# A change to a kernel

A Trainium2 kernel in Tile for eight cores. Each change is traced through the code before it is run; then its result is given, and at the end why.

## The inputs

From the reference program:

~~~python
D_MODEL = 2048
BATCH = 1
SEQ = 512
DEPTH = 1
D_MIX = D_MODEL
NSA_HEADS = 16
NSA_KV_GROUPS = 4
NSA_REP = NSA_HEADS // NSA_KV_GROUPS
HEAD_DIM = 64
NSA_WIDTH = NSA_HEADS * HEAD_DIM
GMLP_WIDTH = D_MIX - NSA_WIDTH
GMLP_GROUPS = 8
GMLP_GROUP_DIM = GMLP_WIDTH // GMLP_GROUPS
GMLP_CHUNK = 128
CMP_BLOCK = 32
CMP_STRIDE = 16
CMP_HIDDEN = 256
SEL_BLOCK = 64
SEL_TOPK = 16
WINDOW = 512
Q_BLOCK = 128
N_BRANCH = 3
Q_COLS = NSA_WIDTH
KV_COLS = NSA_KV_GROUPS * HEAD_DIM
GATE_COLS = NSA_HEADS * N_BRANCH
IN_COLS = Q_COLS + 6 * KV_COLS + GATE_COLS + 2 * GMLP_WIDTH
D_FF = 5632
CONV_WIDTH = 3
NORM_EPS = 1e-6
LN_EPS = 1e-5
NEG_BIG = -1e30
SEL_BIG = 1e9
kernel_name = "hybrid_nsa_gmlp_convffn"
_drawn_inputs = setup_float32
def setup_float32(seed: int = 0) -> dict:
    key = jax.random.key(0)
    ks = jax.random.split(key, 18)
    f32 = jnp.float32
    nrm = lambda k, shape, s: jax.random.normal(k, shape, f32) * s
    return {
        "x": nrm(ks[0], (BATCH, SEQ, D_MODEL), 1.0),
        "attn_norm_w": 1.0 + nrm(ks[1], (D_MODEL,), 0.02),
        "w_in": nrm(ks[2], (D_MODEL, IN_COLS), D_MODEL ** -0.5),
        "q_norm_w": 1.0 + nrm(ks[3], (HEAD_DIM,), 0.02),
        "k_norm_w": 1.0 + nrm(ks[4], (N_BRANCH, HEAD_DIM), 0.02),
        "cmp_pos": nrm(ks[5], (2, CMP_BLOCK, HEAD_DIM), 0.1),
        "cmp_w1": nrm(ks[6], (2, CMP_BLOCK * HEAD_DIM, CMP_HIDDEN), (CMP_BLOCK * HEAD_DIM) ** -0.5),
        "cmp_w2": nrm(ks[7], (2, CMP_HIDDEN, HEAD_DIM), CMP_HIDDEN ** -0.5),
        "gmlp_ln_w": 1.0 + nrm(ks[8], (GMLP_WIDTH,), 0.02),
        "gmlp_ln_b": nrm(ks[9], (GMLP_WIDTH,), 0.02),
        "spatial_w": nrm(ks[10], (GMLP_GROUPS, GMLP_CHUNK, GMLP_CHUNK), 0.5 * GMLP_CHUNK ** -0.5),
        "spatial_b": 1.0 + nrm(ks[11], (GMLP_GROUPS, GMLP_CHUNK), 0.1),
        "w_out": nrm(ks[12], (D_MIX, D_MODEL), D_MIX ** -0.5),
        "ffn_norm_w": 1.0 + nrm(ks[13], (D_MODEL,), 0.02),
        "w_up": nrm(ks[14], (D_MODEL, 2 * D_FF), D_MODEL ** -0.5),
        "conv_w": nrm(ks[15], (CONV_WIDTH, 2 * D_FF), CONV_WIDTH ** -0.5),
        "conv_b": nrm(ks[16], (2 * D_FF,), 0.02),
        "w_down": nrm(ks[17], (D_FF, D_MODEL), D_FF ** -0.5),
    }
def setup_float32(seed=0):
    import zlib
    import numpy as np
    out = dict(_drawn_inputs(seed))
    spreads = {}
    factors = {'attn_norm_w': 4.316,
     'q_norm_w': 8.0,
     'k_norm_w': 8.0,
     'gmlp_ln_w': 8.0,
     'gmlp_ln_b': 8.0,
     'ffn_norm_w': 4.065,
     'conv_b': 4.262}
    for name, (base, spread) in spreads.items():
        noise = np.random.default_rng([zlib.crc32(name.encode()), seed]).standard_normal(out[name].shape)
        drawn = base * np.exp(spread * noise) if base else spread * noise
        out[name] = jnp.asarray(drawn.astype(out[name].dtype))
    for name, factor in factors.items():
        out[name] = (out[name] * factor).astype(out[name].dtype)
    return out
def setup_inputs():
    return {k: jnp.asarray(v).astype(jnp.bfloat16) for k, v in setup_float32(0).items()}
~~~

## The kernel

This version passes the check below. Parts that the changes do not touch are left out, as marked.

~~~python
import numpy as np
import concourse.bass as bass
from concourse import mybir
AF = mybir.ActivationFunctionType
ALU = mybir.AluOpType
AX = mybir.AxisListType
BF = mybir.dt.bfloat16
F16 = mybir.dt.float16
F32 = mybir.dt.float32
EIGHT = ("core_a", "core_b", "hbm")
NEG = -1e30
C_G = (2.0 / np.pi) ** 0.5
def input_shard_spec():
    return {
        "w_out": (None, EIGHT),
        "w_down": (None, EIGHT),
        "spatial_w": (EIGHT, None, None),
        "spatial_b": (EIGHT, None),
        "gmlp_ln_w": (EIGHT,),
        "gmlp_ln_b": (EIGHT,),
        "ffn_norm_w": (EIGHT,),
    }
def _consts():
# ... lines 24 to 26 left out
    ident = np.eye(128, dtype=np.float32)
    mask_t = np.where(p[:, None] <= p[None, :], 0.0, NEG)
    tri = np.zeros((128, 512))
    tri[:, 384:] = np.where(p[None, :] <= p[:, None], 0.0, NEG)
    n = np.arange(32)
    t = np.arange(512)
    ok = (16 * n[None, :] + 31 <= t[:, None]) & (n[None, :] < 31)
    tc_ = np.where(ok, 0.0, NEG).reshape(4, 128, 32).transpose(1, 0, 2).reshape(128, 128)
    mct = np.full((128, 512), NEG)
# ... lines 36 to 49 left out
    s2 = (sl - s1.astype(np.float32)).astype(np.float16)
    qrows = np.repeat(np.stack([s1, s2], 1)[:, :, None], 512, axis=2)
    qrows = qrows.reshape(32, 512).astype(np.float16)
    par = np.stack([np.full((2, 128), v) for v in ([[0], [1]], [[1], [0]])]).astype(bf)
    pair = (p[:, None] % 64 == p[None, :] % 64).astype(np.float32)
    qrows = qrows.reshape(8, 2, 2, 512).transpose(0, 2, 1, 3).reshape(16, 1024)
    return pair, par, cb, ident.astype(np.float16), ident, krows, qrows
def kernel(tc, ins, outs):
    nc = tc.nc
    V, S, G, PE, SP = nc.vector, nc.scalar, nc.gpsimd, nc.tensor, nc.sync
# ... lines 60 to 65 left out
    ):
        def T(pool, shape, dt, name, **kw):
            return pool.tile(shape, dt, name=name, **kw)
        def PA(shape, dt=F32, tag="A"):
            ctr[0] += 1
            tot = 512 if dt == F32 else 1024
            t = ps.tile([128, tot], dt, name=f"ps{ctr[0]}", tag=tag)
            v = t[:, : int(np.prod(shape[1:]))]
            if len(shape) == 3:
                v = v.rearrange("p (a b) -> p a b", a=shape[1])
            if len(shape) == 4:
                v = v.rearrange("p (a b c) -> p a b c", a=shape[1], b=shape[2])
            return v
        def W(shape, dt, name, bufs=2, pool=None):
            ctr[0] += 1
            return (pool or wk).tile(shape, dt, name=f"{name}_{ctr[0]}", tag=name, bufs=bufs)
        mix = T(per, [128, 8, 4, 256], BF, "mix")
        mixA = [mix[:, :, 0], mix[:, :, 1]]
        mixB = [mix[:, :, 2], mix[:, :, 3]]
        x1g = [T(per, [128, 8, 2, 256], BF, f"x1g{h}") for h in range(2)]
        lng = T(per, [128, 8, 8], F32, "lng")
        ssg = [T(per, [128, 8, 2], F32, f"ssg{h}") for h in range(2)]
        ag0t = T(per, [128, 8, 3, 256], BF, "ag0")
        ag1t = [T(per, [128, 8, 2, 256], BF, f"ag1{h}") for h in range(2)]
        ag2t = T(per, [64, 8, 256], BF, "ag2")
        ag0f = ag0t[:].rearrange("p r t c -> p (r t c)").bitcast(F16)
        kvg = [ag0f[:, h * 2048 : h * 2048 + 2048].rearrange("p (r c) -> p r c", r=8) for h in range(2)]
        ag1f = ag1t[0][:].rearrange("p r t c -> p (r t c)").bitcast(F16)
        ccg = ag1f[0:64, 0:768].rearrange("p (r c) -> p r c", r=8)
        ag0 = [ag0t[:], mix[:, :, 0:3]]
        ag1 = [t[:] for t in ag1t]
        ag2 = [ag2t[:], mix[0:64, :, 3]]
        shared = [mix] + x1g + [lng] + ssg + [ag0t] + ag1t + [ag2t]
        cc_cm = tc.collective(
            replica_groups=[list(range(8))], shared_outs=[t[:] for t in shared], sems=24
        )
        cc = cc_cm.__enter__()
        sem = iter(cc.sems)
        def bcast(dst, src, pat):
            s = next(sem)
            inc = cc.remote_dma_broadcast_einops(dst, src, remote_sem=s, repeat=pat)
            return lambda: cc.wait_inc(s, inc, acquire=[dst])
        ET = mybir.EngineType
        ms = tc.manual_schedule(engines={ET.PE, ET.Activation, ET.DVE, ET.Pool, ET.SP})
        ms.__enter__()
        wo = T(per, [128, 16, 256], BF, "wo")
        wu1 = T(per, [128, 16, 768], BF, "wu1")
# ... lines 113 to 118 left out
        vr2 = T(per, [128, 128], BF, "vr2")
        vc1 = T(per, [128, 64], F32, "vc1")
        vc2 = T(per, [128, 64], F32, "vc2")
        identb, mask_t = cb[:, 0:128], cb[:, 128:256]
# ... lines 123 to 137 left out
        QA = T(wk, [128, 2, 512], F16, "QA")
        QB = T(wk, [128, 2, 512], F16, "QB")
        KS = T(wk, [128, 512], F16, "KS")
        KW = T(wk, [128, 512], F16, "KW")
        KC = T(wk, [128, 128], F16, "KC")
        xs = T(per, [128, 4, 256], BF, "xs")
        early_cm = tc.sbuf_pool(name="early", bufs=1)
        early = early_cm.__enter__()
# ... lines 146 to 148 left out
        sb_bc = T(early, [128, 128], BF, "sb_bc")
        wi = T(early, [128, 16, 582], BF, "wi")
        w1 = T(early, [128, 16, 256], BF, "w1")
        xTs = [
            x1g[i][:].rearrange("p r t c -> p (r t c)").bitcast(F16).rearrange("p (t k) -> p t k", k=8) for i in range(2)
        ]
        xo = T(early, [128, 1024], BF, "xo")
        xoT = [T(early, [128, 64, 8], F16, f"xoT{i}") for i in range(2)]
        pair = T(early, [128, 128], F32, "pair")
        wz = T(early, [128, 256], BF, "wz")
        def ld(dst, src):
            SP.dma_start(out=dst, in_=src)
        def wi_load(lo, off, n):
            ld(wi[:, :, lo : lo + n], win[:, :, bass.ds(off, n)])
        half_neg = T(per, [128, 8], F32, "half_neg")
        V.memset(wz[:], 0.0)
        V.memset(half_neg[:], -0.5)
        for i in range(2):
            ld(xo[64 * i : 64 * i + 64, :], x[0, bass.ds(pid * 64, 64), 1024 * i : 1024 * i + 1024])
        S.dma_start(out=id16[:], in_=d_i16[:, :])
        S.dma_start(out=vr1[0:16, :], in_=ins["attn_norm_w"].rearrange("(r c) -> r c", c=128))
        S.dma_start(out=pair[:], in_=d_pair[:, :])
        S.dma_start(out=vr1[35:36, :], in_=ins["gmlp_ln_w"].rearrange("(o d) -> o d", o=1))
        wact = T(per, [128, 1], BF, "wact")
        S.activation(wact[:], wz[:, 0:1], AF.Square)
        V.memset(QA[64:128], 0.0)
        V.memset(QB[0:64], 0.0)
        V.memset(KC[0:64, :], 0.0)
        V.memset(ones32[:], 1.0)
        V.memset(onesb[:], 1.0)
        gpid = G.partition_id()
        gpar = gpid % 2
        G.dma_start(
            out=vr1[16:32, :], in_=ins["cmp_pos"].rearrange("i (c l) d -> (i c) (l d)", l=2)[bass.ds(gpar * 16, 16), :]
        )
        for i in range(2):
            cs = slice(64 * i, 64 * i + 64)
# ... lines 186 to 193 left out
        def gate(ap):
            ld(scr[0:1, ntok[0] : ntok[0] + 1], ap if ap.dtype == BF else ap.bitcast(BF)[:, 0:1])
            ntok[0] += 1
        scr = T(per, [128, 64], BF, "scr")
        ntok = [0]
        last = []
        def bulk(dst, src):
            if len(last) >= 2:
                prev = last.pop(0)
                ld(scr[0:1, ntok[0] : ntok[0] + 1], prev)
                ntok[0] += 1
            ld(dst, src)
            d2 = dst[0:1]
            while len(d2.shape) > 2:
                d2 = d2[:, 0]
            last.append(d2[:, 0:1])
        def loads2():
            wi_load(192, pid * 128, 128)
            wi_load(320, pid * 6 + 2560, 6)
            ld(KS[64:128, :], d_kr[:, 0:512])
            ld(KW[0:64, :], d_kr[:, 512:1024])
            for k in range(0, 16, 8):
                ld(w1[:, k : k + 8], ins["cmp_w1"].rearrange("i (c p) n -> p i c n", p=128)[:, bass.ds(par, 1), k : k + 8])
            ld(w2[:], ins["cmp_w2"].rearrange("i (c p) n -> p i c n", p=128)[:, bass.ds(par, 1)])
            ld(KC[64:128, :], d_kr[:, 1024:1152])
            ld(cb[:], d_b[:, :])
            ld(QA[67:69], d_qr[bass.ds(pid * 2, 2), :].rearrange("s (a c) -> s a c", a=2))
            ld(QB[3:5], d_qr[bass.ds(pid * 2, 2), :].rearrange("s (a c) -> s a c", a=2))
        def loads2b():
            for k in range(0, 16, 8):
                ld(wi[:, k : k + 8, 326:454], win[:, k : k + 8, bass.ds(pid * 128 + 3632, 128)])
            ld(spw[:], ins["spatial_w"][0])
            ld(lnb_bc[:], ins["gmlp_ln_b"][:].partition_broadcast(128))
            ld(sb_bc[:], ins["spatial_b"].rearrange("o d -> (o d)").partition_broadcast(128))
            for k in range(0, 16, 8):
                ld(wi[:, k : k + 8, 454:582], win[:, k : k + 8, bass.ds(pid * 128 + 2608, 128)])
        wor = ins["w_out"].rearrange("(k p) n -> p k n", p=128)
        wup = ins["w_up"].rearrange("(k p) n -> p k n", p=128)
        def loads3():
            for q in (2, 3, 0, 1):
                bulk(wo[:, q * 4 : q * 4 + 4], wor[:, q * 4 : q * 4 + 4])
            ld(xs[:], x[0].rearrange("(b p) n -> p b n", p=128)[:, :, bass.ds(pid * 256, 256)])
            for q in range(4):
                for half in range(2):
                    bulk(
                        wu1[:, q * 4 : q * 4 + 4, half * 384 : half * 384 + 384],
                        wup[:, q * 4 : q * 4 + 4, bass.ds(pid * 704 + 5632 * half, 384)],
                    )
            late_small()
        def late_small():
            for half in range(2):
                o = pid * 704 + 5632 * half
                for w in range(3):
                    a = ins["conv_w"][w][bass.ds(o, 640)].rearrange("(r c) -> r c", c=128)
                    ld(vr2[w * 10 + half * 5 : w * 10 + half * 5 + 5, :], a)
                cs = slice(64 * half, 64 * half + 64)
                ld(vr2[30:33, cs], ins["conv_w"][:, bass.ds(o + 640, 64)])
                ld(vr2[33 + half * 5 : 38 + half * 5, :], ins["conv_b"][bass.ds(o, 640)].rearrange("(r c) -> r c", c=128))
                ld(vr2[43:44, cs], ins["conv_b"][bass.ds(o + 640, 64)].rearrange("(o c) -> o c", o=1))
            ld(id32[:], d_i32[:, :])
        def rsqrt(dst, ss, eps):
            n = ss.shape[-1]
            m_ = W([128, 8], F32, "rs", 4)
            V.tensor_scalar(m_[:, 0:n], ss, eps, None, ALU.add)
            G.tensor_tensor(dst, m_[:, 0:n], half_neg[:, 0:n], ALU.pow)
        CX = T(early, [128, 512], F16, "CX")
        VT = T(wk, [128, 4, 2, 65], F16, "VT")
        V.memset(VT[:], 1.0)
        VC = T(wk, [128, 65], F16, "VC")
        V.memset(VC[:], 0.0)
        V.memset(VC[0:32, 64:65], 1.0)
        uT = T(wk, [128, 512], F16, "uT")
# ... lines 266 to 284 left out
        def warm(n):
            p_ = PA([128, 512], tag="A")
            for _ in range(n):
                PE.matmul(p_[:, 0:256], wz[:, 0:128], wz[:], start=True, stop=True)
# ... lines 289 to 335 left out
        def blk_x(b, k):
            return xTs[k // 8][:, b * 128 : b * 128 + 128, k % 8]
        def proj_x(b, lo, hi):
            if lo == 0:
                pxs[b] = PA([128, 192])
            for k in range(lo, hi):
                PE.matmul(pxs[b], blk_x(b, k), wi[:, k, 0:192], start=k == 0, stop=k == 15)
        def proj_q(h):
            p_ = PA([128, 2, 134], tag="B")
            pqs[h] = p_
            for i in range(2):
                for k in range(16):
                    PE.matmul(p_[:, i], blk_x(2 * h + i, k), wi[:, k, 192:326], start=k == 0, stop=k == 15)
        def diags(r):
            out_ = []
            for i in range(4):
                t = W([128, 128], F16, "qkd", 8, early)
                V.tensor_scalar(t[:], id16[:], r[:, i : i + 1], None, ALU.mult)
                out_.append(t)
            return out_
        def stats(srcs):
            sq = W([128, 2, 128], BF, "qksq", 2, early)
            if len(srcs) == 1:
                S.activation(sq[:], srcs[0], AF.Square)
            else:
                for i, s_ in enumerate(srcs):
                    S.activation(sq[:, i], s_, AF.Square)
            ss_ = W([128, 4], F32, "qkss")
            V.tensor_reduce(ss_[:], sq[:].rearrange("p b (a d) -> p (b a) d", d=64), AX.X, ALU.add)
            r = W([128, 4], F32, "qkr")
            rsqrt(r[:], ss_[:], 64e-6)
            return r
        st_ = {}
        def cx1(h):
            r = stats([pxs[2 * h + i][:, 0:128] for i in range(2)])
            tx = W([128, 2, 128], F16, "tokx", 2, early)
            tcx = W([128, 2, 128], F16, "tokc", 2, early)
            for i in range(2):
                p_ = pxs[2 * h + i]
                S.copy(tx[:, i], p_[:, 0:128])
                V.tensor_copy(
                    tcx[:, i].rearrange("p (o d) -> p o d", o=2), p_[:, 128:192].unsqueeze(1).broadcast_to((128, 2, 64))
                )
            st_["x", h] = (r, tx, tcx)
        def cx2(h):
            r, tx, tcx = st_["x", h]
            d = diags(r)
            pk = PA([128, 4, 128], tag="B")
            for x_ in range(2):
                for i in range(2):
                    PE.matmul(pk[:, 2 * x_ + i], tx[:, i], d[2 * i + x_][:], start=True, stop=True)
            pc = PA([128, 2, 128], tag="B")
            for i in range(2):
                PE.matmul(pc[:, i], tcx[:, i], id16[:], start=True, stop=True)
            st_["x2", h] = (pk, pc)
        def cx3(h):
            pk, pc = st_["x2", h]
            hs = slice(h * 256, h * 256 + 256)
            S.copy(CX[:, hs], pc.rearrange("p b t -> p (b t)"))
            kp = W([128, 2, 128], F32, "kp", 2, early)
            for x_ in range(2):
                rows = slice(64 * x_, 64 * x_ + 64)
                V.tensor_scalar(kp[rows], pk[rows, 2 * x_ : 2 * x_ + 2], kcol[rows, 0:1], None, ALU.mult)
            for i in range(2):
                V.scalar_tensor_tensor(
                    pay[:, 2 * h + i], pxs[2 * h + i][:, 0:128], vc1[:, 36:37], kp[:, i], ALU.mult, ALU.add
                )
        def cq1(h):
            p_ = pqs[h]
            r = stats([p_[:, :, 0:128]])
            S.copy(tokq[h][:, :, 64:192], p_[:, :, 0:128])
            S.activation(gat[:, 2 * h : 2 * h + 2], p_[:, :, 128:134], AF.Tanh, scale=0.5)
            st_["q", h] = r
        def cq2(h):
            d = diags(st_["q", h])
            tq = tokq[h]
            pa = PA([128, 2, 2, 128], tag="B")
            pb = PA([128, 2, 2, 128], tag="B")
            for a in range(2):
                for i in range(2):
                    PE.matmul(pa[:, a, i], tq[:, i, 64 + 64 * a : 192 + 64 * a], d[2 * i + a][:], start=True, stop=True)
            for a in range(2):
                for i in range(2):
                    PE.matmul(pb[:, a, i], tq[:, i, 64 * a : 128 + 64 * a], d[2 * i + a][:], start=True, stop=True)
            hs = slice(h * 256, h * 256 + 256)
            S.activation(QA[0:64, :, hs], pa[0:64].rearrange("p a i t -> p a (i t)"), AF.Copy, scale=qw8_t[0:64, 0:1])
            V.tensor_scalar(
                QB[64:128, :, hs], pb[64:128].rearrange("p a i t -> p a (i t)"), qw8_t[64:128, 0:1], None, ALU.mult
            )
        def kv_in(h):
            hs = slice(h * 256, h * 256 + 256)
            S.copy(KS[0:64, hs], kvg[h][0:64, bass.ds(vslot, 1), :].rearrange("p o c -> p (o c)"))
            S.copy(KW[64:128, hs], kvg[h][64:128, bass.ds(vslot, 1), :].rearrange("p o c -> p (o c)"))
            S.copy(
                VT[:, 2 * h : 2 * h + 2, :, 0:64],
                kvg[h][:, bass.ds(vslot + 1, 1), :].rearrange("p o (b a d) -> p (o b) a d", b=2, a=2),
            )
        def gates():
            g = gat[:].rearrange("p b c -> p (b c)")
            G.tensor_scalar(g, g, 0.5, 0.5, ALU.mult, ALU.add)
        def proj_v(b):
            p_ = PA([128, 128])
            for k in range(16):
                PE.matmul(p_, blk_x(b, k), wi[:, k, 326:454], start=k == 0, stop=k == 15)
            S.activation(vg[:, b], p_, AF.Gelu_apprx_tanh, accum_out=lns[:, b, 0:1])
            j_ = W([128, 128], BF, "vsq", 2, early)
            S.activation(j_[:], vg[:, b], AF.Square, accum_out=lns[:, b, 1:2])
        ups_ = {}
        def proj_u():
            p_ = PA([128, 512])
            for k in range(16):
                PE.matmul(p_, wi[:, k, 454:582], xTs[k // 8][:, :, k % 8], start=k == 0, stop=k == 15)
            ups_["u"] = p_
        def post_u():
            p_ = ups_["u"]
            t = W([128, 512], F32, "gel", 1, early)
            S.activation(t[:], p_, AF.Square)
            V.tensor_scalar(t[:], t[:], C_G * 0.044715, C_G, ALU.mult, ALU.add)
            V.tensor_tensor(t[:], t[:], p_, ALU.mult)
            S.activation(t[:], t[:], AF.Tanh)
            V.scalar_tensor_tensor(uT[:], t[:], 1.0, p_, ALU.add, ALU.mult)
        def compress0():
            nn = 31
            blk = W([128, 16, 32], F16, "blk", 1, early)
            st_["blk"] = blk
            for half in range(2):
                rows = slice(64 * half, 64 * half + 64)
                ap = CX[rows, :].rearrange("p (n c l) -> p n c l", c=8, l=2)
                for ch in range(2):
                    G.tensor_tensor(
                        blk[rows, ch * 8 : ch * 8 + 8, 0:nn],
                        ap[:, ch : ch + nn, :, half].rearrange("p n c -> p c n"),
                        vc1[rows, 16 + 8 * ch : 24 + 8 * ch].unsqueeze(2).broadcast_to((64, 8, nn)),
                        ALU.add,
                    )
        def compress():
            nn = 31
            blk = st_["blk"]
            ph = PA([128, 2, 32], tag="B")
            st_["ph"] = ph
            for ct in range(2):
                for c in range(16):
                    PE.matmul(
                        ph[:, ct, 0:nn], w1[:, c, ct * 128 : ct * 128 + 128], blk[:, c, 0:nn],
                        start=c == 0, stop=c == 15,
                    )
        def compress1():
            S.activation(hidT[:, :, 0:31], st_["ph"][:, :, 0:31], AF.Gelu_apprx_tanh)
        def compress2():
            pk = PA([128, 64], tag="B")
            for ct in range(2):
                PE.matmul(pk, hidT[:, ct, :], w2[:, ct], start=ct == 0, stop=ct == 1)
            V.tensor_copy(kct[:, 0:64], pk)
            V.tensor_copy(kcx[0:32, 32:96], pk[0:32, :])
            j_ = W([128, 64], F32, "kcj", 1, early)
            ss = W([128, 1], F32, "kcss")
            S.activation(j_[:], pk, AF.Square, accum_out=ss[:])
            r = W([128, 1], F32, "kcr")
            rsqrt(r[:], ss[:], 64e-6)
            st_["c"] = r
        def compress3():
            r = st_["c"]
            d = W([128, 128], F16, "qkd", 8, early)
            V.tensor_scalar(d[:], id16[:], r[:, 0:1], None, ALU.mult)
            pt = PA([128, 128], tag="B")
            PE.matmul(pt, kct[:], d[:], start=True, stop=True)
            V.tensor_scalar(kcx[0:64, 0:32], pt[0:64, 0:32], vc1[0:64, 34:35], 8.0, ALU.mult, ALU.mult)
        def cc_in():
            S.copy(KC[0:64, 0:32], ccg[:, bass.ds(vslot, 1), 0:32].rearrange("p o c -> p (o c)"))
            S.copy(VC[0:32, 0:64], ccg[0:32, bass.ds(vslot + 1, 1), 32:96].rearrange("p o c -> p (o c)"))
        oT = [T(wk, [128, 256], BF, f"oT{h}") for h in range(2)]
        KQ = ((KS, QA), (KW, QB))
        def att_s(h, heads=(0, 1)):
            for a in heads:
                for i in range(2):
                    b = 2 * h + i
                    bs = slice(b * 128, b * 128 + 128)
                    nk = (b + 1) * 128
                    for br, (K, Q) in enumerate(KQ):
                        p_ = PA([128, 512], tag="B")
                        PE.matmul(p_[:, 0:nk], Q[:, a, bs], K[:, 0:nk], start=True, stop=True)
                        j_ = W([128, 512], BF, "sj", 3, early)
                        V.tensor_tensor_reduce(
                            out=j_[:, 0:nk], in0=p_[:, 0:nk], in1=trim[:, 512 - nk : 512], op0=ALU.add, op1=ALU.max,
                            scale=1.0, scalar=-3e38, accum_out=mx[h][:, a, i, br : br + 1],
                        )
        def att_sc(h):
            p_ = PA([128, 4, 32], tag="B")
            for a in range(2):
                for i in range(2):
                    b = 2 * h + i
                    bs = slice(b * 128, b * 128 + 128)
                    PE.matmul(p_[:, 2 * a + i], QA[:, a, bs], KC[:, 0:32], start=True, stop=True)
            t = W([128, 4, 32], F32, "scm", 2, early)
            tm = tcm[:, h * 64 : h * 64 + 64]
            for a in range(2):
                V.tensor_tensor(
                    t[:, 2 * a : 2 * a + 2].rearrange("p i n -> p (i n)"),
                    p_[:, 2 * a : 2 * a + 2].rearrange("p i n -> p (i n)"), tm, ALU.add,
                )
            V.tensor_reduce(mx[h][:, :, :, 2].rearrange("p a i -> p (a i)"), t[:], AX.X, ALU.max)
        def att_t(h):
            hs = slice(h * 256, h * 256 + 256)
            V.tensor_scalar(mt[h][:, :, :, 64:67], mx[h][:], -60000.0, -1.0, ALU.max, ALU.mult)
            V.tensor_scalar(mt[h][:, :, :, 0:3], mx[h][:], -60000.0, -1.0, ALU.max, ALU.mult)
            pm = PA([128, 4, 128], F16, tag="B")
            for a in range(2):
                for i in range(2):
                    PE.transpose(pm[:, 2 * a + i], mt[h][:, a, i], id16[:])
            S.copy(QA[64:67, :, hs], pm[64:67].rearrange("p (a i) q -> p a (i q)", a=2))
            V.tensor_copy(QB[0:3, :, hs], pm[0:3].rearrange("p (a i) q -> p a (i q)", a=2))
        PT = {}
        def att_e(h):
            blocks = (2 * h, 2 * h + 1)
            hs = slice(h * 256, h * 256 + 256)
            for a in range(2):
                for br, (K, Q) in enumerate(KQ):
                    pt = W([128, 4, 256], F16, "PT", 4)
                    PT[h, a, br] = pt
                    for j0 in range(0, 2 * h + 2, 2):
                        p_ = PA([128, 2, 256], tag="B")
                        for j in (j0, j0 + 1):
                            ks_ = K[:, j * 128 : j * 128 + 128]
                            o_ = p_[:, j - j0]
                            if j < blocks[0]:
                                PE.matmul(o_, ks_, Q[:, a, hs], start=True, stop=True)
                            elif j == blocks[0]:
                                PE.matmul(o_, ks_, Q[:, a, hs], start=True, stop=False)
                                PE.matmul(o_[:, 0:128], identb, mask_t, start=False, stop=True)
                            else:
                                bs = slice(blocks[1] * 128, blocks[1] * 128 + 128)
                                PE.matmul(o_[:, 0:128], ks_, Q[:, a, bs], start=True, stop=False)
                                PE.matmul(o_[:, 0:128], identb, mask_t, start=False, stop=True)
                        n = 512 if j0 < blocks[0] else 384
                        S.activation(
                            pt[:, j0 : j0 + 2].rearrange("p a b -> p (a b)")[:, 0:n],
                            p_.rearrange("p a b -> p (a b)")[:, 0:n], AF.Exp,
                        )
            p_ = PA([128, 2, 256], tag="B")
            for a in range(2):
                PE.matmul(p_[:, a], KC[:], QA[:, a, hs], start=True, stop=False)
                PE.matmul(p_[:, a], identb, mct[:, hs], start=False, stop=True)
            pt = W([128, 2, 256], F16, "PTc", 1)
            S.activation(pt[:], p_, AF.Exp)
            PT[h, 2] = pt
        def att_o(h):
            pos = []
            for i in range(2):
                b = 2 * h + i
                po = PA([128, 6, 65], tag="B")
                pos.append(po)
                for a in range(2):
                    for br in range(2):
                        for j in range(b + 1):
                            if j < 2 * h + 1:
                                l = PT[h, a, br][:, j, i * 128 : i * 128 + 128]
                            else:
                                l = PT[h, a, br][:, j, 0:128]
                            PE.matmul(po[:, 3 * a + 1 + br], l, VT[:, j, br], start=j == 0, stop=j == b)
                for a in range(2):
                    PE.matmul(po[:, 3 * a], PT[h, 2][:, a, i * 128 : i * 128 + 128], VC[:], start=True, stop=True)
            cfs = [W([128, 6], F32, "cf") for _ in range(2)]
            o1s = [W([128, 6, 64], F16, "o1", 2) for _ in range(2)]
            o2s = [W([128, 2, 64], F16, "o2") for _ in range(2)]
            for i in range(2):
                V.tensor_scalar(cfs[i][:], pos[i][:, :, 64], 1e-30, None, ALU.max)
            for i in range(2):
                V.reciprocal(cfs[i][:], cfs[i][:])
            for i in range(2):
                V.tensor_tensor(cfs[i][:], cfs[i][:], gat[:, 2 * h + i], ALU.mult)
            for i in range(2):
                V.tensor_tensor(
                    o1s[i][:], pos[i][:, :, 0:64], cfs[i][:].unsqueeze(2).broadcast_to((128, 6, 64)), ALU.mult
                )
            for i in range(2):
                ov = o1s[i][:].rearrange("p (a r) d -> p a r d", a=2)
                V.tensor_tensor(o2s[i][:], ov[:, :, 0], ov[:, :, 1], ALU.add)
            for i in range(2):
                ov = o1s[i][:].rearrange("p (a r) d -> p a r d", a=2)
                V.tensor_tensor(o2s[i][:], o2s[i][:], ov[:, :, 2], ALU.add)
            pT = PA([128, 2, 128], F16, tag="B")
            for i in range(2):
                PE.transpose(pT[:, i], o2s[i][:].rearrange("p a d -> p (a d)"), id16[:])
            S.copy(oT[h][:], pT.rearrange("p i t -> p (i t)"))
        wT = T(wk, [128, 128], F16, "wT")
        GC = T(wk, [128, 128], F32, "GC")
        def gmlp_setup():
            sm = W([128, 128], F16, "spm", 1, early)
            G.affine_select(sm[:], spw[:], pattern=[[-1, 128]], base=0, channel_multiplier=1, compare_op=ALU.is_ge, fill=0.0)
            p_ = PA([128, 128], F16, tag="B")
            PE.transpose(p_, sm[:], id16[:])
            V.tensor_copy(wT[:], p_)
            p2 = PA([128, 128], tag="B")
            PE.matmul(p2, lnb_bc[:], wT[:], start=True, stop=True)
            V.tensor_tensor(GC[:], p2, sb_bc[:], ALU.add)
            V.tensor_scalar(GC[:], GC[:], 0.5, None, ALU.mult)
        bT = [T(wk, [128, 256], BF, f"bT{h}") for h in range(2)]
        lnm = {}
        def gmlp_stats():
            st = W([128, 8], F32, "lst")
            V.tensor_reduce(st[:], lng[:].rearrange("p r c -> p c r"), AX.X, ALU.add)
            s3 = st[:].rearrange("p (b s) -> p b s", s=2)
            mu = T(wk, [128, 4], F32, "mu")
            V.tensor_scalar(mu[:], s3[:, :, 0], 1.0 / 1024, None, ALU.mult)
            mu2 = W([128, 4], F32, "mu2")
            V.tensor_tensor(mu2[:], mu[:], mu[:], ALU.mult)
            var = W([128, 4], F32, "var")
            V.scalar_tensor_tensor(var[:], s3[:, :, 1], 1.0 / 1024, mu2[:], ALU.mult, ALU.subtract)
            r = T(wk, [128, 4], F32, "lr")
            rsqrt(r[:], var[:], 1e-5)
            lnm["mu"], lnm["r"] = mu, r
        def gmlp():
            mu, r = lnm["mu"], lnm["r"]
            p_ = PA([128, 4, 128], tag="B")
            for b in range(4):
                vh = W([128, 128], F16, "vh")
                V.tensor_scalar(vh[:], vg[:, b], mu[:, b : b + 1], r[:, b : b + 1], ALU.subtract, ALU.mult)
                PE.matmul(p_[:, b], vh[:], wT[:], start=True, stop=True)
            t = W([128, 4, 128], F16, "gt", 1)
            V.scalar_tensor_tensor(
                t[:], p_, lnw_h[:, 0:1], GC[:].unsqueeze(1).broadcast_to((128, 4, 128)), ALU.mult, ALU.add
            )
            for h in range(2):
                V.tensor_tensor(
                    bT[h][:], t[:, 2 * h : 2 * h + 2].rearrange("p a b -> p (a b)"), uT[:, 256 * h : 256 * h + 256], ALU.mult
                )
        x1r = [T(per, [128, 2, 256], BF, f"x1r{h}") for h in range(2)]
        x1w = [T(wk, [128, 2, 256], BF, f"x1w{h}") for h in range(2)]
        sst = [T(wk, [128, 2], F32, f"sst{h}") for h in range(2)]
        sqx = {}
        def wout(h):
            sq = W([128, 2, 256], BF, "x1sq", 2)
            sqx[h] = sq
            for ct in range(2):
                p_ = PA([128, 256])
                cs = slice(ct * 128, ct * 128 + 128)
                for R in range(8):
                    PE.matmul(p_, wo[:, 8 + R, cs], mixB[h][:, R], start=R == 0, stop=False)
                for i in range(2):
                    PE.matmul(p_[:, i * 128 : i * 128 + 128], xs[:, 2 * h + i, cs], identb, start=False, stop=False)
                for R in range(8):
                    PE.matmul(p_, wo[:, R, cs], mixA[h][:, R], start=False, stop=R == 7)
                V.tensor_scalar(x1w[h][:, ct], p_, vc1[:, 38 + ct : 39 + ct], None, ALU.mult)
                S.activation(sq[:, ct], p_, AF.Square)
                S.copy(x1r[h][:, ct], p_)
        def x1ss(h):
            sq = sqx[h]
            p2 = PA([128, 2], tag="B")
            for i in range(2):
                for ct in range(2):
                    PE.matmul(p2[:, i : i + 1], sq[:, ct, i * 128 : i * 128 + 128], onesb[:, 0:1], start=ct == 0, stop=ct == 1)
            V.tensor_copy(sst[h][:], p2)
        R2 = [T(per, [128, 256], F32, f"R2{h}") for h in range(2)]
        def r2(h):
            s = W([128, 2], F32, "r2s")
            V.tensor_reduce(s[:], ssg[h][:].rearrange("p r c -> p c r"), AX.X, ALU.add)
            r = W([128, 2], F32, "r2r")
            rsqrt(r[:], s[:], 2048e-6)
            p_ = PA([128, 256], tag="B")
            for i in range(2):
                d = W([128, 128], F32, "r2d")
                V.tensor_scalar(d[:], id32[:], r[:, i : i + 1], 2048.0**0.5, ALU.mult, ALU.mult)
                PE.matmul(p_[:, i * 128 : i * 128 + 128], ones32[:], d[:], start=True, stop=True)
            V.tensor_copy(R2[h][:], p_)
        qw8_t = T(per, [128, 1], F32, "qw8")
        kcol = T(per, [128, 1], F32, "kcol")
        pv = PA([128, 64], F32, tag="B")
        PE.matmul(pv[:, 0:40], vr1[0:40, :], id16[0:40, 0:40], start=True, stop=True)
        V.tensor_copy(vc1[:, 0:40], pv[:, 0:40])
        lnw_h = T(per, [128, 1], F32, "lnw_h")
        V.tensor_scalar(lnw_h[:], vc1[:, 35:36], 0.5, None, ALU.mult)
        V.tensor_copy(qw8_t[:], vc1[:, 32:33])
        V.scalar_tensor_tensor(kcol[:], vc1[:, 33:34], 8.0, vc1[:, 37:38], ALU.mult, ALU.mult)
        warm(16)
        for b in range(4):
            proj_x(b, 0, 8)
        for b in range(2):
            proj_x(b, 8, 16)
        cx1(0)
        for b in range(2, 4):
            proj_x(b, 8, 16)
        cx2(0)
        cx1(1)
        cx3(0)
        w_k0 = bcast(kvg[0], pay[:, 0:2].rearrange("p b c -> p (b c)"), "R p c -> S p R c")
        gate(pay[0:1, 1, 0:1])
        loads2b()
        loads3()
        proj_q(0)
        cx2(1)
        cq1(0)
        cx3(1)
        w_k1 = bcast(kvg[1], pay[:, 2:4].rearrange("p b c -> p (b c)"), "R p c -> S p R c")
        w_k0()
        w_k1()
        compress0()
        proj_q(1)
        cq2(0)
        cq1(1)
        compress()
        kv_in(0)
        att_s(0, (0,))
        compress1()
        cq2(1)
        proj_v(0)
        proj_v(1)
        att_s(0, (1,))
        compress2()
        proj_v(2)
        proj_v(3)
        compress3()
        w_cc = bcast(ccg, kcx[:], "R p c -> S p R c")
        w_cc()
        w_ln = bcast(lng[:], lns[:].rearrange("p b s -> p (b s)"), "R p c -> S p R c")
        w_ln()
        gates()
        kv_in(1)
        att_s(1, (0,))
        cc_in()
        att_sc(0)
        att_sc(1)
        att_t(0)
        att_s(1, (1,))
        att_e(0)
        proj_u()
        gmlp_setup()
        gmlp_stats()
        att_t(1)
        att_o(0)
        w_a0 = bcast(mixA[0], oT[0][:], "R p c -> S p R c")
        w_a0()
        att_e(1)
        post_u()
        early_cm.__exit__(None, None, None)
        late_cm = tc.sbuf_pool(name="late", bufs=1)
        late = late_cm.__enter__()
        wu2 = T(late, [128, 16, 640], BF, "wu2")
        wd = T(late, [128, 40, 256], BF, "wd")
        wd5 = T(late, [128, 4, 256], BF, "wd5")
        tail = T(late, [128, 11, 2], BF, "tail")
        actp = [T(late, [128, 6, 256], BF, f"actp{h}") for h in range(2)]
        mg = [T(late, [128, 4, 256], BF, f"mg{h}") for h in range(2)]
        for half in range(2):
            for q in range(4):
                bulk(
                    wu2[:, q * 4 : q * 4 + 4, half * 256 : half * 256 + 256],
                    wup[:, q * 4 : q * 4 + 4, bass.ds(pid * 704 + 5632 * half + 384, 256)],
                )
        for half in range(2):
            bulk(wu2[:, :, 512 + 64 * half : 576 + 64 * half], wup[:, :, bass.ds(pid * 704 + 5632 * half + 640, 64)])
        wdr = ins["w_down"].rearrange("(r x) n -> r x n", r=8)
        for r_ in range(8):
            bulk(wd[:, r_ * 5 : r_ * 5 + 5, :], wdr[r_, 0:640, :].rearrange("(j p) n -> p j n", p=128))
        for half in range(2):
            SP.dma_start(
                out=wd5[64 * half : 64 * half + 64],
                in_=wdr.rearrange("(m t) x n -> t x m n", t=2)[half, 640:704],
            )
        V.memset(tail[:], 0.0)
        gmlp()
        w_b0 = bcast(mixB[0], bT[0][:], "R p c -> S p R c")
        w_b0()
        w_b1 = bcast(mixB[1], bT[1][:], "R p c -> S p R c")
        w_b1()
        att_o(1)
        w_a1 = bcast(mixA[1], oT[1][:], "R p c -> S p R c")
        w_a1()
        wout(0)
        w_x0 = bcast(x1g[0][:], x1w[0][:], "R p t c -> S p R t c")
        w_x0()
        wout(1)
        x1ss(0)
        w_s0 = bcast(ssg[0][:], sst[0][:], "R p c -> S p R c")
        w_s0()
        w_x1 = bcast(x1g[1][:], x1w[1][:], "R p t c -> S p R t c")
        w_x1()
        ms.__exit__(None, None, None)
        pv2 = PA([128, 64], F32, tag="B")
        PE.matmul(pv2[:, 0:44], vr2[0:44, :], id16[0:44, 0:44], start=True, stop=True)
        V.tensor_copy(vc2[:, 0:44], pv2[:, 0:44])
        ups = {}
        def vcol(w, ti):
            c = w * 10 + ti if ti < 10 else 30 + w
            return vc2[:, c : c + 1]
        def up_cols(j):
            if j < 3:
                return [(wu1, j * 128, 128), (wu1, 384 + j * 128, 128)]
            if j < 5:
                return [(wu2, (j - 3) * 128, 128), (wu2, 256 + (j - 3) * 128, 128)]
            return [(wu2, 512, 128)]
        def up_mm(h, j):
            cols = up_cols(j)
            n = len(cols)
            p_ = PA([128, n, 256])
            ups[h, j] = p_
            for i, (w, c, m_) in enumerate(cols):
                for k in range(16):
                    PE.matmul(p_[:, i], w[:, k, c : c + 128], x1g[h][:, k // 2, k % 2], start=k == 0, stop=k == 15)
        def up_post(h, j):
            n = 2 if j < 5 else 1
            p_ = ups[h, j]
            tl = [j, 5 + j] if n == 2 else [10]
            cv = []
            for i, ti in enumerate(tl):
                hb = W([128, 258], BF, "hb", 4, late)
                G.tensor_copy(hb[:, 0:2], tail[:, ti])
                V.tensor_tensor(hb[:, 2:258], p_[:, i], R2[h][:], ALU.mult)
                if h == 0:
                    G.tensor_copy(tail[:, ti], hb[:, 256:258])
                c = W([128, 256], BF, "cv", 4)
                V.tensor_scalar(c[:], hb[:, 0:256], vcol(0, ti), vc2[:, 33 + ti : 34 + ti], ALU.mult, ALU.add)
                V.scalar_tensor_tensor(c[:], hb[:, 1:257], vcol(1, ti), c[:], ALU.mult, ALU.add)
                V.scalar_tensor_tensor(c[:], hb[:, 2:258], vcol(2, ti), c[:], ALU.mult, ALU.add)
                cv.append(c)
            sg = W([128, 256], BF, "sg", 3, late)
            if n == 2:
                S.activation(sg[:], cv[0][:], AF.Silu)
                V.tensor_tensor(actp[h][:, j], sg[:], cv[1][:], ALU.mult)
            else:
                S.activation(sg[0:64], cv[0][0:64], AF.Silu)
                V.tensor_tensor(actp[h][0:64, j], sg[0:64], cv[0][64:128], ALU.mult)
        def ffn_up(h):
            waits = []
            for j in range(6):
                up_mm(h, j)
                if h == 0 and j == 0:
                    r2(0)
                    x1ss(1)
                    waits.append(bcast(ssg[1][:], sst[1][:], "R p c -> S p R c"))
                    waits[-1]()
                if h == 0 and j == 3:
                    r2(1)
                up_post(h, j)
                if j == 2:
                    waits.append(bcast(ag0[h], actp[h][:, 0:3], "R p t c -> S p R t c"))
                if j == 4:
                    waits.append(bcast(ag1[h], actp[h][:, 3:5], "R p t c -> S p R t c"))
                if j == 5:
                    waits.append(bcast(ag2[h], actp[h][0:64, 5], "R p c -> S p R c"))
            for w in waits[-3:]:
                w()
        def down(h):
# ... lines 878 to 880 left out
            for i in range(2):
# ... lines 882 to 889 left out
                for R in range(8):
                    for j in range(2):
                        PE.matmul(p_, ag1[h][:, R, j, bs], wd[:, R * 5 + 3 + j], start=False, stop=False)
                for ct in range(2):
                    PE.matmul(p_[:, ct * 128 : ct * 128 + 128], x1r[h][:, ct, bs], identb, start=False, stop=False)
                for m_ in range(4):
                    PE.matmul(p_, mg[h][:, m_, bs], wd5[:, m_], start=False, stop=m_ == 3)
                op = W([128, 256], BF, "outp", 2)
                V.tensor_copy(op[:], p_)
                dst = x1g[h][:].rearrange("p (i r) t c -> p i r (t c)", i=2)[:, i].rearrange("p r (t c) -> p (r t) c", t=2)
                w = bcast(dst, op[:], "R p c -> S p R c")
                w()
                SP.dma_start(
# ... lines 903 to 907 left out
        down(1)
        cc_cm.__exit__(None, None, None)
        late_cm.__exit__(None, None, None)
~~~

## The check

Each version is built for the chip and then run in the instruction-level simulator with its race detector on. The run must end, and the outputs must be finite and agree with the reference within bounds. A version can fail by a data race, a semaphore race, a deadlock, NaN or inf, wrong values, a read of memory that it has not written, or a refusal by the build. The simulator fills memory that was never written with NaN and refuses most reads of bytes that still belong to an earlier tile. Tile gives a tile its slot at its first write; tiles of one tag take their slots in the order in which the code first writes them, while other ready work may be reordered; a deadlock over slots is found when the kernel is built.

## Change 1, to the kernel above

~~~diff
--- before.py
+++ after.py
@@ -97,7 +97,7 @@
         ag2 = [ag2t[:], mix[0:64, :, 3]]
         shared = [mix] + x1g + [lng] + ssg + [ag0t] + ag1t + [ag2t]
         cc_cm = tc.collective(
-            replica_groups=[list(range(8))], shared_outs=[t[:] for t in shared], sems=24
+            replica_groups=[list(range(8))], shared_outs=[t[:] for t in shared], sems=26
         )
         cc = cc_cm.__enter__()
         sem = iter(cc.sems)
@@ -170,7 +170,7 @@
         S.dma_start(out=pair[:], in_=d_pair[:, :])
         S.dma_start(out=vr1[35:36, :], in_=ins["gmlp_ln_w"].rearrange("(o d) -> o d", o=1))
         wact = T(per, [128, 1], BF, "wact")
-        S.activation(wact[:], wz[:, 0:1], AF.Square)
+        S.activation(wact[:], wz[:, 0:1], AF.Gelu_apprx_tanh)
         V.memset(QA[64:128], 0.0)
         V.memset(QB[0:64], 0.0)
         V.memset(KC[0:64, :], 0.0)
@@ -426,6 +426,7 @@
             hs = slice(h * 256, h * 256 + 256)
             S.copy(KS[0:64, hs], kvg[h][0:64, bass.ds(vslot, 1), :].rearrange("p o c -> p (o c)"))
             S.copy(KW[64:128, hs], kvg[h][64:128, bass.ds(vslot, 1), :].rearrange("p o c -> p (o c)"))
+        def vt_in(h):
             S.copy(
                 VT[:, 2 * h : 2 * h + 2, :, 0:64],
                 kvg[h][:, bass.ds(vslot + 1, 1), :].rearrange("p o (b a d) -> p (o b) a d", b=2, a=2),
@@ -441,19 +442,13 @@
             j_ = W([128, 128], BF, "vsq", 2, early)
             S.activation(j_[:], vg[:, b], AF.Square, accum_out=lns[:, b, 1:2])
         ups_ = {}
-        def proj_u():
-            p_ = PA([128, 512])
-            for k in range(16):
-                PE.matmul(p_, wi[:, k, 454:582], xTs[k // 8][:, :, k % 8], start=k == 0, stop=k == 15)
-            ups_["u"] = p_
+        def proj_u(lo, hi):
+            if lo == 0:
+                ups_["u"] = PA([128, 512])
+            for k in range(lo, hi):
+                PE.matmul(ups_["u"], wi[:, k, 454:582], xTs[k // 8][:, :, k % 8], start=k == 0, stop=k == 15)
         def post_u():
-            p_ = ups_["u"]
-            t = W([128, 512], F32, "gel", 1, early)
-            S.activation(t[:], p_, AF.Square)
-            V.tensor_scalar(t[:], t[:], C_G * 0.044715, C_G, ALU.mult, ALU.add)
-            V.tensor_tensor(t[:], t[:], p_, ALU.mult)
-            S.activation(t[:], t[:], AF.Tanh)
-            V.scalar_tensor_tensor(uT[:], t[:], 1.0, p_, ALU.add, ALU.mult)
+            S.activation(uT[:], ups_["u"], AF.Gelu_apprx_tanh)
         def compress0():
             nn = 31
             blk = W([128, 16, 32], F16, "blk", 1, early)
@@ -550,7 +545,7 @@
             hs = slice(h * 256, h * 256 + 256)
             for a in range(2):
                 for br, (K, Q) in enumerate(KQ):
-                    pt = W([128, 4, 256], F16, "PT", 4)
+                    pt = W([128, 4, 256], F16, "PT", 4) if h else W([128, 2, 256], F16, "PT0", 4, early)
                     PT[h, a, br] = pt
                     for j0 in range(0, 2 * h + 2, 2):
                         p_ = PA([128, 2, 256], tag="B")
@@ -575,7 +570,7 @@
             for a in range(2):
                 PE.matmul(p_[:, a], KC[:], QA[:, a, hs], start=True, stop=False)
                 PE.matmul(p_[:, a], identb, mct[:, hs], start=False, stop=True)
-            pt = W([128, 2, 256], F16, "PTc", 1)
+            pt = W([128, 2, 256], F16, "PTc", 1) if h else W([128, 2, 256], F16, "PTc0", 1, early)
             S.activation(pt[:], p_, AF.Exp)
             PT[h, 2] = pt
         def att_o(h):
@@ -628,7 +623,6 @@
             p2 = PA([128, 128], tag="B")
             PE.matmul(p2, lnb_bc[:], wT[:], start=True, stop=True)
             V.tensor_tensor(GC[:], p2, sb_bc[:], ALU.add)
-            V.tensor_scalar(GC[:], GC[:], 0.5, None, ALU.mult)
         bT = [T(wk, [128, 256], BF, f"bT{h}") for h in range(2)]
         lnm = {}
         def gmlp_stats():
@@ -676,6 +670,7 @@
                 for R in range(8):
                     PE.matmul(p_, wo[:, R, cs], mixA[h][:, R], start=False, stop=R == 7)
                 V.tensor_scalar(x1w[h][:, ct], p_, vc1[:, 38 + ct : 39 + ct], None, ALU.mult)
+                bcast(x1g[h][:, :, ct], x1w[h][:, ct], "R p c -> S p R c")()
                 S.activation(sq[:, ct], p_, AF.Square)
                 S.copy(x1r[h][:, ct], p_)
         def x1ss(h):
@@ -703,7 +698,7 @@
         PE.matmul(pv[:, 0:40], vr1[0:40, :], id16[0:40, 0:40], start=True, stop=True)
         V.tensor_copy(vc1[:, 0:40], pv[:, 0:40])
         lnw_h = T(per, [128, 1], F32, "lnw_h")
-        V.tensor_scalar(lnw_h[:], vc1[:, 35:36], 0.5, None, ALU.mult)
+        V.tensor_copy(lnw_h[:], vc1[:, 35:36])
         V.tensor_copy(qw8_t[:], vc1[:, 32:33])
         V.scalar_tensor_tensor(kcol[:], vc1[:, 33:34], 8.0, vc1[:, 37:38], ALU.mult, ALU.mult)
         warm(16)
@@ -731,41 +726,51 @@
         compress0()
         proj_q(1)
         cq2(0)
+        kv_in(0)
         cq1(1)
         compress()
-        kv_in(0)
-        att_s(0, (0,))
+        att_s(0)
         compress1()
+        compress2()
         cq2(1)
+        kv_in(1)
         proj_v(0)
-        proj_v(1)
-        att_s(0, (1,))
-        compress2()
-        proj_v(2)
-        proj_v(3)
         compress3()
         w_cc = bcast(ccg, kcx[:], "R p c -> S p R c")
         w_cc()
+        proj_v(1)
+        att_s(1, (0,))
+        proj_v(2)
+        proj_v(3)
         w_ln = bcast(lng[:], lns[:].rearrange("p b s -> p (b s)"), "R p c -> S p R c")
         w_ln()
-        gates()
-        kv_in(1)
-        att_s(1, (0,))
+        gmlp_setup()
         cc_in()
+        att_s(1, (1,))
+        proj_u(0, 8)
         att_sc(0)
         att_sc(1)
+        proj_u(8, 16)
         att_t(0)
-        att_s(1, (1,))
+        att_t(1)
+        post_u()
         att_e(0)
-        proj_u()
-        gmlp_setup()
+        vt_in(0)
+        att_e(1)
+        vt_in(1)
         gmlp_stats()
-        att_t(1)
+        gates()
         att_o(0)
         w_a0 = bcast(mixA[0], oT[0][:], "R p c -> S p R c")
         w_a0()
-        att_e(1)
-        post_u()
+        gmlp()
+        w_b0 = bcast(mixB[0], bT[0][:], "R p c -> S p R c")
+        w_b0()
+        att_o(1)
+        w_a1 = bcast(mixA[1], oT[1][:], "R p c -> S p R c")
+        w_a1()
+        w_b1 = bcast(mixB[1], bT[1][:], "R p c -> S p R c")
+        w_b1()
         early_cm.__exit__(None, None, None)
         late_cm = tc.sbuf_pool(name="late", bufs=1)
         late = late_cm.__enter__()
@@ -792,23 +797,11 @@
                 in_=wdr.rearrange("(m t) x n -> t x m n", t=2)[half, 640:704],
             )
         V.memset(tail[:], 0.0)
-        gmlp()
-        w_b0 = bcast(mixB[0], bT[0][:], "R p c -> S p R c")
-        w_b0()
-        w_b1 = bcast(mixB[1], bT[1][:], "R p c -> S p R c")
-        w_b1()
-        att_o(1)
-        w_a1 = bcast(mixA[1], oT[1][:], "R p c -> S p R c")
-        w_a1()
         wout(0)
-        w_x0 = bcast(x1g[0][:], x1w[0][:], "R p t c -> S p R t c")
-        w_x0()
         wout(1)
         x1ss(0)
         w_s0 = bcast(ssg[0][:], sst[0][:], "R p c -> S p R c")
         w_s0()
-        w_x1 = bcast(x1g[1][:], x1w[1][:], "R p t c -> S p R t c")
-        w_x1()
         ms.__exit__(None, None, None)
         pv2 = PA([128, 64], F32, tag="B")
         PE.matmul(pv2[:, 0:44], vr2[0:44, :], id16[0:44, 0:44], start=True, stop=True)
@@ -829,8 +822,10 @@
             p_ = PA([128, n, 256])
             ups[h, j] = p_
             for i, (w, c, m_) in enumerate(cols):
-                for k in range(16):
-                    PE.matmul(p_[:, i], w[:, k, c : c + 128], x1g[h][:, k // 2, k % 2], start=k == 0, stop=k == 15)
+                for n_, k in enumerate((*range(0, 16, 2), *range(1, 16, 2))):
+                    PE.matmul(
+                        p_[:, i], w[:, k, c : c + 128], x1g[h][:, k // 2, k % 2], start=n_ == 0, stop=n_ == 15
+                    )
         def up_post(h, j):
             n = 2 if j < 5 else 1
             p_ = ups[h, j]
~~~

### Trace

1. The hunks in order.
   - `sems` goes from 24 to 26.
   - The Act warm-up function on `wact` becomes `Gelu_apprx_tanh`.
   - `kv_in` is split: the `VT` copy moves into `vt_in`.
   - `proj_u` runs in two halves on one tag-A bank. `post_u` becomes one gelu into `uT`, and `gel` disappears.
   - `att_e(0)` writes new early tags `PT0` ([128,2,256], 4 bufs) and `PTc0`.
   - `GC` and `lnw_h` lose their 0.5.
   - `wout` broadcasts `x1g[h][:, :, ct]` per `ct`; `w_x0` and `w_x1` go.
   - The main sequence is reordered. `gmlp`, `att_o(1)` and their broadcasts move ahead of `early_cm.__exit__`.
   - `up_mm` visits even k first, then odd k.

2. Semaphores. Each `bcast` takes `next(sem)`. Printed calls before: k0, k1, cc, ln, a0, b0, b1, a1, x0, s0, x1 = 11; `ssg[1]` 1; `ffn_up` 3×2 = 6; `down` 2×2 = 4; total 22 of 24. The two others fit the filling of `xTs` from `xoT`, in lines 289 to 335, which are left out. After: x0 and x1 become four calls, so 24 printed plus 2 is 26, which is the new constant. Each semaphore still serves one broadcast and one `wait_inc`.

3. Gelu scaling. The old `uT` was (tanh+1)·p, twice gelu, with 0.5 applied through `lnw_h` and `GC`. The new `uT` is gelu itself, with `lnw_h` copied from `vc1[:, 35:36]` and `GC` unhalved, so the product in `gmlp` is the same. An ACTIVATE from PSUM into F16 SBUF is legal, and the function already serves `proj_v`. `wz` is memset before `wact` reads it.

4. Split accumulation of `proj_u`. `proj_u(0, 8)` allocates a tag-A [128,512] fp32 tile, exactly one 2 KiB bank, with start at k=0. Then `att_sc(0)` and `att_sc(1)` run PE work in tag-B banks; `proj_u(8, 16)` ends with stop at k=15. Could a start in between clear the half sum? The Trainium skill limits the clear to the bank written, and two live tiles do not share a bank. No tag-A tile is allocated between. `post_u` reads only afterwards.

5. The early `kv_in`. `kv_in(0)` follows `w_k0()` and `w_k1()`, and writes KS and KW columns 0:256. `att_s(0)` needs nk=128 and 256, and QA/QB columns from `cq2(0)`, which precedes. `kv_in(1)` follows `cq2(1)`; `att_s(1, …)` needs nk=384 and 512, all present.
   The maxima must be taken before rows 64:67 of QA are filled: `att_s(0)`, both `att_s(1, …)` and both `att_sc` all stand before `att_t(0)`, so QA still holds its zeros there. `cc_in` precedes `att_sc`. Every slot of `mx[h]` is written before `att_t(h)`: branches 0 and 1 by `att_s`, 2 by `att_sc`.

6. `vt_in`. `VT` is memset to 1.0, so column 64 stays. `vt_in(0)` and `vt_in(1)` precede `att_o(0)`, which reads `VT[:, 0:2]`, and `att_o(1)`, which reads `VT[:, 0:4]`. The late read of `kvg` lies in `ag0t`, which `bcast(ag0[0], …)` of another core overwrites. That core's `actp[0]` needs `x1g[0]` from this core, whose `wout(0)` matmuls follow `att_o(1)`'s matmuls on PE, and those read the `VT` that `vt_in(1)` wrote. The chain closes the question.

7. `PT0`. For h=0, j0=0 only, blocks[0]=0, so n=384 and flat columns 0:384 are written. `att_o(0)` reads, for i=0, `[:, 0, 0:128]`; for i=1, `[:, 0, 128:256]` and `[:, 1, 0:128]`, flat 256:384. Nothing unwritten is read. With `att_e(1)` now ahead of `att_o(0)`, eight PT tiles are live: four `PT0` and four `PT`. A shared tag of 4 would have blocked PE; separate tags give each a slot. `PTc0` and `PTc` are likewise apart.

8. Space. Early grows by 4×1024 + 1024 and loses `gel` at 2048: 3072 bytes more. Printed early tiles sum to about 48.6 KB before. Late holds `wu2` 20480, `wd` 20480, `wd5` 2048, `actp` 6144, `mg` 4096, `hb` and `sg` about 3.6 KB, so about 57 KB in the same region. Some early tiles may lie in left-out lines, so the total cannot be formed exactly.

9. Order and slots. Does `compress1` after eight `att_s(0)` tiles deadlock tag B? `ph` is held, but its reader on Act needs only `compress`; Act has nothing of `att_s` ahead of it, so it frees the bank regardless. `compress2` then waits on Act and feeds V and Pool; `compress3` still follows `cq2(1)`, so `qkd` keeps its order. `gates` precedes `att_o(0)`. `gmlp_stats` follows `w_ln`, and `gmlp` follows `post_u`, `gmlp_setup` and `gmlp_stats`.
   `gmlp_setup` makes PE wait for Pool's `affine_select`, possibly behind `w_cc` and `w_ln`. What feeds those is `proj_v` and `compress3`, all earlier on PE on every core, so there is no cycle.

10. Pool exit. After `early_cm.__exit__` the code writes late tiles. The last early reader is `att_o(0)` on `PT0`; `sj`, `scm`, `spm`, `wi` end earlier. `gmlp` and `att_o(1)` use wk and per tiles. The SP `bulk` loads into late wait for these releases, and no earlier PE work needs those loads.

11. `x1g` broadcasts. The destination [128,8,256] has stride 512 across ranks, like `mixA[0]`, and the source `x1w[h][:, ct]` is [128,256]. V writes `ct=1` of `x1w` while a transfer reads `ct=0`: disjoint columns.
   Could a remote write hit `xTs`, which aliases `x1g`, while a peer still runs `proj_u`? The sender's `wout(0)` needs `mixA[0]` from every peer; each peer's `oT[0]` comes from PE transposes in `att_o(0)`, after `proj_u(8, 16)`. The Trainium skill states that PE matmuls complete in program order, so peers are done reading. Removed waits `w_x0`/`w_x1` are replaced by the immediate `()` on all four calls, which acquire both halves before `up_mm`.

12. `up_mm`. The sequence 0,2,…,14,1,…,15 covers all sixteen k, pairing weight row k with `x1g[h][:, k // 2, k % 2]`; start at n_=0 (k=0), stop at n_=15 (k=15). The group for i=0 ends before i=1 starts in the shared bank, so clearing bits loses nothing.

13. Weighing. No fault survived. The riskiest new access is the per-`ct` remote write into `x1g`, closed by `wout(0)`'s read of `mixA[h][:, R]` behind every peer's `proj_u`; next is the late `kvg` read in `vt_in`. Left-out lines carry residual risk for space and the two unseen semaphores. The forecast is that the version passes.

Verdict before the run: it passes the check (chance of passing: 84 in 100).

### Result

The version passed the check.

## Why change 1 passed

A near version deadlocked:

~~~text
concourse.bass_interp.DeadlockException: Deadlock detected!
Tile PT_132_960 (needed by I-964, InstActivation from kernel.py::565) is waiting for a slot of tag 'PT' of pool 'wk' (bufs=4); all of that tag's slots are held by PT_122_924, PT_124_931, PT_126_938, PT_128_945.
Tile ps139_983 (needed by I-984, InstMatmult from kernel.py::556) is waiting for a slot of tag 'B' of pool 'ps' (bufs=4); all of that tag's slots are held by ps133_961, ps134_965, ps136_972, ps137_976.
If the tiles on a line above must be live at the same time, raise bufs= for their tag or give some of them another tag.
[cut]
~~~

From that version to this one:

~~~diff
--- before.py
+++ after.py
@@ -546,5 +546,5 @@
             for a in range(2):
                 for br, (K, Q) in enumerate(KQ):
-                    pt = W([128, 4, 256], F16, "PT", 4)
+                    pt = W([128, 4, 256], F16, "PT", 4) if h else W([128, 2, 256], F16, "PT0", 4, early)
                     PT[h, a, br] = pt
                     for j0 in range(0, 2 * h + 2, 2):
@@ -571,5 +571,5 @@
                 PE.matmul(p_[:, a], KC[:], QA[:, a, hs], start=True, stop=False)
                 PE.matmul(p_[:, a], identb, mct[:, hs], start=False, stop=True)
-            pt = W([128, 2, 256], F16, "PTc", 1)
+            pt = W([128, 2, 256], F16, "PTc", 1) if h else W([128, 2, 256], F16, "PTc0", 1, early)
             S.activation(pt[:], p_, AF.Exp)
             PT[h, 2] = pt
~~~

The likeliest break is the new order `att_e(0)`, `vt_in(0)`, `att_e(1)`, …, `att_o(0)`. The four `PT` tiles of h=0 stay live until the matmuls of `att_o(0)`, which PE reaches only after those of `att_e(1)`.

The near version gave both halves the tag `"PT"` with 4 slots. Its message shows `PT_122_924` to `PT_128_945`, by the counter likely the four h=0 tiles, holding every slot while Act's I-964 waits to write `PT_132_960`. Act therefore cannot drain PSUM. Four tag-B banks, `ps133_961` to `ps137_976`, fill, and PE stops at I-984 for `ps139_983`, before it can reach `att_o(0)`, whose reads would free the slots.

The line `W([128, 4, 256], F16, "PT", 4) if h else W([128, 2, 256], F16, "PT0", 4, early)` gives h=0 its own four slots, so `att_e(1)` finds `PT` empty. The one-slot `PTc` would not by the code have closed this cycle alone: Act would wait with one tag-B bank undrained, and PE could still take banks for `att_o(0)`, whose matmuls free that slot. `PTc0` removes that wait; no run shows it alone.

The kernel before the change was safe by order: `att_o(0)` stood before `att_e(1)`.

The rule, that a tile waits at its first write until a slot of its tag is free, comes from the stated check and the message. Two blocks suffice for `PT0`: h=0 writes flat columns 0:384 and reads no others.

On a chip. No chip run of this version is shown, and a pass in the simulator leaves that open.

The trace in hindsight. The forecast was right. Step 7 decided it: eight PT tiles live at once, "separate tags give each a slot", and the near run confirms the block.

Step 11 has one false clause: "has stride 512 across ranks, like `mixA[0]`". The 512 is right for `x1g`, but `mix` is [128, 8, 4, 256], so `mixA[0]` steps 1024 elements per rank. Nothing depends on it. Step 9 lets Pool's `affine_select` stand behind `w_cc` and `w_ln`; such a wait executes nothing and holds no engine, so at most the sends could stand ahead of it. Step 10 names `PT0` as the last early tile read, but the last matmuls of `att_o(0)` read `PTc0`; the order it argues is the same.

The recounts hold: 24 printed broadcasts, 3072 bytes of early growth, 48576 early bytes before, about 57 KB late. Step 2 rested on left-out lines for two semaphores, and step 8 for part of the early pool. The pass settles both doubts: the build found the space, and 26 semaphores were enough.

To carry over. When a later stage's writers are moved ahead of an earlier stage's readers, count the tiles of each tag that are live together against its `bufs`, and check whether the engine that must free the slots is itself stalled behind the writer waiting for one.
